# A change to a kernel

A Trainium2 kernel in raw Bass. Each change is traced through the code before it is run; then its result is given, and at the end why.

## The inputs

From the reference program:

~~~python
D_MODEL = 1024
BATCH = 1
SEQ = 256
DEPTH = 4
GRID_W = 64
CTX_LEN = 256
N_MIXERS = 3
EPS = 1e-6
NEG_INF = -1e30
ROPE_BASE = 10000.0
ADA_STD = 0.02
A_HEADS = 16
A_KV_HEADS = 4
A_HEAD_DIM = 64
A_WINDOW = 128
A_BLOCK = 128
A_WIDTH = A_HEADS * A_HEAD_DIM
A_KV_WIDTH = A_KV_HEADS * A_HEAD_DIM
A_IN = 2 * A_WIDTH + 2 * A_KV_WIDTH
B_HEADS = 8
B_NOPE = 128
B_ROPE = 64
B_VDIM = 128
B_Q_RANK = 256
B_KV_RANK = 128
B_BLOCK = 128
B_WIDTH = B_HEADS * B_VDIM
B_IN = B_Q_RANK + B_KV_RANK + B_ROPE + B_WIDTH
C_HEADS = 4
C_QK_DIM = 128
C_V_DIM = 256
C_QK_WIDTH = C_HEADS * C_QK_DIM
C_WIDTH = C_HEADS * C_V_DIM
C_CONV = 5
C_CHUNK = 128
C_IN = 2 * C_QK_WIDTH + 3 * C_WIDTH + 4 * C_HEADS
F_BIAS = 3.0
DEPTH_2 = 1
ATTN_HEADS = 8
ATTN_HD = 64
ATTN_WIDTH = ATTN_HEADS * ATTN_HD
DILATED_PATTERNS = ((128, 1), (512, 4), (2048, 16))
ATTN_BLOCK = 128
DN_HEADS = 4
DN_KD = 128
DN_VD = 128
DN_QK_WIDTH = DN_HEADS * DN_KD
DN_V_WIDTH = DN_HEADS * DN_VD
CONV_K = 4
DN_CHUNK = 64
def setup_inputs(seed=0):
    out = dict(first_inputs(seed))
    for name, value in second_inputs(seed + 1).items():
        if name != "x":
            out[name + "_2"] = value
    return out
def setup_inputs(seed=0):
    import zlib
    import numpy as np
    out = dict(_drawn_inputs(seed))
    spreads = {}
    factors = {'l0_sink': 8.0,
     'l1_g_qa': 3.266,
     'l3_sink': 8.0,
     'norm1_w_2': 4.444,
     'dt_bias_2': 4.01,
     'dn_norm_w_2': 7.798,
     'b_router_2': 64.0,
     'b1_2': 64.0,
     'b2_2': 64.0,
     'norm2_w_2': 8.0}
    for name, (base, spread) in spreads.items():
        noise = np.random.default_rng([zlib.crc32(name.encode()), seed]).standard_normal(out[name].shape)
        drawn = base * np.exp(spread * noise) if base else spread * noise
        out[name] = jnp.asarray(drawn.astype(out[name].dtype))
    for name, factor in factors.items():
        out[name] = (out[name] * factor).astype(out[name].dtype)
    return out
~~~

## The kernel

This version passes the check below. Parts that the changes do not touch are left out, as marked.

~~~python
from contextlib import ExitStack
import concourse.bass as bass
from concourse import mybir
F32 = mybir.dt.float32
I32 = mybir.dt.int32
U32 = mybir.dt.uint32
ALU = mybir.AluOpType
ACT = mybir.ActivationFunctionType
AX = mybir.AxisListType.X
P = 128
D = 1024
KT = D // P
LAT = 256
CTX = 256
TOK = LAT + CTX
TT = TOK // P
CH = 512
SLOTS = 3
EPS = 1e-6
NEG = -1e30
class Signal:
    def __init__(self, sem):
        self.sem, self.base = sem, 0
    def at(self, n):
        return self.base + n
    def passed(self, n):
        self.base += n
class Chain:
    def __init__(self, sem):
        self.sem, self.n = sem, 0
    def add(self, ins):
        self.n += 1
        return ins.then_inc(self.sem, 1)
# ... lines 34 to 36 left out
class WeightStream:
    def __init__(self, slots, landed, used):
        self.slots, self.landed, self.used = slots, landed, used
        self.chunks, self.first, self.issued = [], {}, 0
    def add(self, name, w, cuts=None):
        self.first[name] = len(self.chunks)
        rows, cols = w.shape
        kt = rows // P
        cuts = cuts or [*range(0, cols, CH * KT // kt), cols]
        for a, b in zip(cuts, cuts[1:]):
            self.chunks.append((w[:, a:b].rearrange("(k p) n -> p k n", p=P), kt))
# ... lines 48 to 51 left out
    def load_until(self, sp, end):
        while self.issued < min(len(self.chunks), end + SLOTS):
            n = self.issued
            if n >= SLOTS:
                sp.wait_ge(self.used.sem, n - SLOTS + 1)
            sp.dma_start(self.view(n), self.chunks[n][0]).then_inc(self.landed[n % SLOTS].sem, 16)
            self.issued += 1
# ... lines 59 to 100 left out
    at, n = {}, 0
    for k, v in tabs.items():
        at[k] = (n, n + v.shape[1])
        n += v.shape[1]
    return np.concatenate([np.asarray(v, np.float32) for v in tabs.values()], 1), at
VECTOR_ROWS = [
# ... lines 107 to 114 left out
def layers_and_experts_kernel(nc, t, consts_at, out):
    ctx = ExitStack()
    with ctx:
# ... lines 118 to 123 left out
        RING_N = SLOTS * KT * CH
        ARENA_N = 22656
        BIG = sb("BIG", [P, RING_N + ARENA_N])
        PW = sb("PW", [P, 4096])
# ... lines 128 to 141 left out
        class Arena:
            def __init__(self, at=0):
                self.at = at
            def take(self, *shape):
                n = 1
                for s in shape:
                    n *= s
                v = BIG[:, RING_N + self.at:RING_N + self.at + n]
                self.at += n
                assert self.at <= ARENA_N, self.at
                names = "abcd"[:len(shape)]
                return v.rearrange(f"p ({' '.join(names)}) -> p {' '.join(names)}",
                                   **dict(zip(names, shape))) if len(shape) > 1 else v
        YT = BIG[:, RING_N:RING_N + KT * TOK].rearrange("p (k t) -> p k t", k=KT)
        SQ = BIG[:, RING_N + KT * TOK:RING_N + 2 * KT * TOK].rearrange("p (k t) -> p k t", k=KT)
        PS = ctx.enter_context(nc.psum_tensor("PS", [P, 8, 512], F32))
# ... lines 158 to 164 left out
        for r, rows in enumerate(VECTOR_ROWS):
# ... lines 166 to 176 left out
        def bcast(name):
            return BC[:, bc_at[name][0]:bc_at[name][1]]
        landed = [sem(f"chunk_landed{i}") for i in range(SLOTS)]
        chunk_used = sem("chunk_used")
        ws = WeightStream(ring, landed, chunk_used)
        EARLY = 8
        ADA = ["l0_w_ada", "l1_w_ada", "l2_w_ada", "l3_w_ada", "w_ada_2"]
        for c in (0, 2, 1, 3):
            ws.add(f"l0_w_ada_{c}", t[ADA[0]][:, c * CH:(c + 1) * CH])
        for i in range(4):
# ... lines 187 to 189 left out
            elif i == 0:
                ws.add("l0_w_in", t["l0_w_in"][:, CH:])
                ws.first["l0_w_in"] -= 1
            else:
                ws.add(f"l{i}_w_in", t[f"l{i}_w_in"], [0, 448, 960, 1472] if i == 1 else None)
# ... lines 195 to 209 stand in the diff
        pool_chain = Chain(ctx.enter_context(nc.semaphore("pool_chain")))
        names = ("vectors_loaded first_loaded early_loaded0 early_loaded1 early_summed early_reduced tokens_loaded consts_loaded late_loaded transposed transposed_taken cond_ready squares_ready squares_added "
                 "square_sum_ready rms_ready inverse_ready rstd_ready scaled_ready tile_ready tile_taken rope_mixed rope_taken "
                 "scores_ready max_ready exp_ready scores_used probs_ready probs_turned turned_copied heads_ready "
                 "heads_taken rows_copied columns_ready columns_taken h_ready normed_ready residual_ready a_ready b_ready c_ready d_ready e_ready f_ready g_ready i_ready j_ready k_ready").split()
        S = {n: sem(n) for n in names}
        def at(name, n):
            return S[name].sem, S[name].at(n)
        def tile_signals(ends):
            said, n = [], 0
            for chunk in ends:
                n += chunk is None
# ... lines 222 to 232 stand in the diff
            def size(self, b):
                return self.starts[b + 1] - self.starts[b]
            def ring(self, j):
                l, c = self.job[j]
                return ws.first[f"l0_w_ada_{c}"] if l == 0 else ws.first[ADA[l]] + c
            def load(self, sp, j):
# ... lines 239 to 257 stand in the diff
                            dve.wait_ge(dve_chain.sem, self.mark[h])
                            ins = nc.vector.scalar_tensor_tensor(sums, w, COND[:, k, c:c + 1], sums, ALU.mult, ALU.add)
                        if k == KT - 1 and h == 1:
                            ins.then_inc(S["early_summed"].sem, 1)
                        else:
                            dve_chain.add(ins)
                            self.mark[h] = dve_chain.n
            def reduce(self, pe, j):
                pe.wait_ge(*at("early_summed", j + 1))
                for h in range(2):
                    row = 3 * j + (h if self.job[j][0] < 4 else 2)
                    for half in range(2):
                        g = 32 * (2 * h + half)
                        ins = nc.tensor.matmul(PS[g:g + 32, self.bank, 0:256], UNIT[:, 31 - row:63 - row],
                                               PART[:, j % 3, h, half * 256:half * 256 + 256], start=(j == 0),
                                               stop=(j == self.early - 1), tile_position=(0, g))
                ins.then_inc(S["early_reduced"].sem, 1)
            def last(self, b):
                return self.starts[b + 1] - 1
            def sums(self):
                return PS[:, self.bank, 0:256]
            def multiply(self, pe, j):
# ... lines 280 to 286 stand in the diff
                        g = 32 * (k % 2 * 2 + half)
                        ins = nc.tensor.matmul(PS[g:g + 32, self.bank, 0:256], COND[:, k, 27 - 3 * m:59 - 3 * m],
                                               w[:, k, half * 256:half * 256 + 256], start=(m == 0 and k < 2),
                                               stop=(j == self.last(b) and k >= KT - 2), tile_position=(0, g))
                ins.then_inc(chunk_used.sem, 1)
            def copy(self, act, b):
                if self.last(b) < self.early:
                    act.wait_ge(*at("early_reduced", self.early))
                else:
# ... lines 296 to 302 stand in the diff
                    ins = nc.tensor.matmul(self.sums()[:, q * n:(q + 1) * n].rearrange("p (h r) -> p h r", h=2),
# ... lines 304 to 310 stand in the diff
                while j < end:
                    l, c = self.job[j]
                    n = 1
                    while j + n < end and self.job[j + n] == (l, c + n):
                        n += 1
                    s = slice(2, 3) if l == 4 else slice(0, 2)
                    bias = col("b_ada_2" if l == 4 else f"l{l}_b_ada")[:, 4 * c:4 * (c + n)].rearrange("p (m h q) -> p q m h", h=2, q=2)
                    dst = modulation(l)[:, 4 * c:4 * (c + n), :].rearrange("p (m h q) s -> p q m h s", h=2, q=2)
                    for q in range(2):
                        ins = nc.vector.tensor_tensor(dst[:, q], turned[:, q, j - first:j - first + n, :, s],
                                                      bias[:, q].unsqueeze(3).to_broadcast([P, n, 2, s.stop - s.start]), ALU.add)
                        if j + n < end or q == 0:
                            dve_chain.add(ins)
                    j += n
                ins.then_inc(S["columns_taken"].sem, 1)
            def steps(self, slots):
# ... lines 327 to 335 left out
                for x, b in ends:
                    for n, step in enumerate(("copy", "turn", "take")):
                        at_slot[x + n].append((step, b))
                return at_slot
            def passed(self):
                for n in ("rows_copied", "columns_ready", "columns_taken"):
                    S[n].passed(self.batches)
# ... lines 343 to 349 stand in the diff
        def square(act, k, tok, sq):
            nc.scalar.activation(sq[:, k, tok], XT[:, k, tok], ACT.Square).then_inc(S["squares_ready"].sem, 1)
        def sum_squares(pe, tok, sums, sq):
            for k in range(KT):
                pe.wait_ge(*at("squares_ready", k + 1))
                ins = nc.tensor.matmul(sums, ones, sq[:, k, tok], start=(k == 0), stop=(k == KT - 1))
# ... lines 356 to 366 left out
        def root(act, sums, tok, nth=0):
            act.wait_ge(*at("square_sum_ready", nth + 1))
            nc.scalar.activation(RMS[:, tok], sums, ACT.Sqrt, bias=const("eps"), scale=1.0 / D).then_inc(S["rms_ready"].sem, 1)
# ... lines 370 to 381 left out
        def norm_rows(dve, tok, rows=range(KT)):
# ... lines 383 to 408 left out
        def first_tiles(pe, pending, tiles, product):
# ... lines 410 to 412 left out
            for s, tok in enumerate((LATENT, CONTEXT)):
                for j, streams, done in tiles:
                    if pending and tok is LATENT and j == 3:
                        sum_added(pe, CONTEXT, PS[:, 7, 0:LAT])
                    if s < streams:
# ... lines 418 to 423 left out
                        if s == streams - 1:
                            ins.then_inc(done[0], 1)
# ... lines 426 to 436 left out
        early = consts_at["eps"][1]
        mods = Modulations([(0, 0), (0, 2)], arena.take(256), 7, [2])
        w_first = BIG[:, RING_N + ARENA_N - KT * CH:].rearrange("p (k n) -> p k n", k=KT)
        with nc.Block() as block:
            @block.sync
            def _(sp):
                sp.dma_start(CONST[:, 0:early], t["consts"][:, 0:early]).then_inc(S["consts_loaded"].sem, 16)
# ... lines 444 to 447 left out
                sp.dma_start(w_first, t["l0_w_in"][:, 0:CH].rearrange("(k p) n -> p k n", p=P)).then_inc(S["first_loaded"].sem, 16)
                ws.load_until(sp, 1)
                sp.dma_start(BC[:], t["broadcast_row"].partition_broadcast(P)).then_inc(S["late_loaded"].sem, 16)
                sp.dma_start(CONST[:, early:], t["consts"][:, early:]).then_inc(S["late_loaded"].sem, 16)
# ... lines 452 to 516 left out
        def project_out(l, ot, streams):
            first = ws.first[f"l{l}_w_out"]
            tiles = [(s, m) for s in range(streams) for m in range(KT)]
            done, n_plain = tile_signals([first + m // 4 if s == streams - 1 and m % 4 == 3 else None for s, m in tiles])
            beside = streams == 2
            with nc.Block() as block:
# ... lines 523 to 530 left out
                def _(pe):
# ... lines 532 to 535 left out
                    for j, (s, m) in enumerate(tiles):
# ... lines 537 to 544 left out
                        ins.then_inc(done[j][0], 1)
# ... lines 546 to 553 left out
                def _(act):
# ... lines 555 to 559 left out
                    for j, (s, m) in enumerate(tiles):
                        act.wait_ge(*done[j])
# ... lines 562 to 614 left out
        def project_out_by_tokens(l, ot):
            first = ws.first[f"l{l}_w_out"]
            done, n_plain = tile_signals([first + m // 4 if m % 4 == 3 else None for m in range(KT)])
            with nc.Block() as block:
# ... lines 619 to 630 left out
                def _(pe):
                    for m in range(KT):
# ... lines 633 to 640 left out
                        ins.then_inc(done[m][0], 1)
# ... lines 642 to 656 left out
                def _(act):
# ... lines 658 to 660 left out
                    for m in range(KT):
                        act.wait_ge(*done[m])
# ... lines 663 to 701 left out
        def attention(units, scale, score, value, mask_of, sink, gate, together=True, mods=None, parts=1):
# ... lines 703 to 716 left out
            with nc.Block() as block:
# ... lines 718 to 721 left out
                def _(pe):
# ... lines 723 to 730 left out
                    def turn(i):
                        for h in range(2):
                            pe.wait_ge(*at("probs_ready", 2 * i + h + 1))
                            if i >= 1:
                                pe.wait_ge(*at("turned_copied", 2 * i + h - 1))
                            for j, kt in enumerate(units[i][2]):
                                ins = nc.tensor.transpose(PS[:, 4 + h, j * P:(j + 1) * P],
                                                          probs[:, i % 2, h, kt * P:(kt + 1) * P], ident)
                            ins.then_inc(S["probs_turned"].sem, 1)
# ... lines 740 to 770 left out
                def _(act):
# ... lines 772 to 784 left out
                    def copies(i):
# ... lines 786 to 788 left out
                        for h in range(2):
                            act.wait_ge(*at("probs_turned", 2 * i + h + 1))
                            nc.scalar.copy(turned[:, i % 2, h, 0:n], PS[:, 4 + h, 0:n]).then_inc(S["turned_copied"].sem, 1)
# ... lines 792 to 862 left out
        def window_layer(i, need_ctx):
# ... lines 864 to 866 left out
            qt, kt_, zt = a.take(8, TOK), a.take(2, TOK), a.take(8, TOK)
            keys = a.take(4, TOK)
# ... lines 869 to 879 stand in the diff
            qtok = TOK if need_ctx else LAT
            pending = i > 0
            ahead = 0 if pending else 1
            tiles = [("q", m, m // 4, m % 4 * P, qtok) for m in range(8)]
            tiles += [("k", m, 2, m * P, TOK) for m in range(2)] + [("v", m, 2, 256, 256) for m in range(TT)]
            tiles += [("z", m, 3 + m // 4, m % 4 * P, qtok) for m in range(8)]
            last = [j + 1 == len(tiles) or tiles[j + 1][2] != x[2] for j, x in enumerate(tiles)]
            done, n_plain = tile_signals([first + x[2] if e and x[2] >= ahead else None for x, e in zip(tiles, last)])
            roped = [j for j, x in enumerate(tiles) if x[0] in "qk"]
            with nc.Block() as block:
                @block.sync
                def _(sp):
# ... lines 892 to 897 left out
                    else:
# ... lines 899 to 903 left out
                        sp.wait_ge(*done[3])
# ... lines 905 to 915 left out
                def _(pe):
# ... lines 917 to 934 left out
                    else:
# ... lines 936 to 943 left out
                        for j in range(4):
                            half_tile(j, range(4, KT)).then_inc(done[j][0], 1)
                        pe.wait_ge(*at("late_loaded", 32))
                    for j, (kind, m, c, x, tok) in enumerate(tiles):
                        if j >= 4:
                            if tiles[j - 1][2] != c:
                                ws.wait(pe, first + c)
                            w = ws.view(first + c)
                            pe.wait_ge(*at("tile_taken", j - 3))
# ... lines 953 to 958 stand in the diff
                                    ops = w[:, k, x:x + P], HT[:, k, 0:tok]
                                ins = nc.tensor.matmul(PS[:, j % 4, 0:tok], *ops, start=(k == 0), stop=(k == KT - 1))
                            ins.then_inc(done[j][0], 1)
# ... lines 962 to 967 left out
                def _(act):
# ... lines 969 to 978 left out
                    for j, (kind, m, c, x, tok) in enumerate(tiles):
                        act.wait_ge(*done[j])
                        if kind == "z" and m == 0 and not pending:
                            act.wait_ge(*at("early_summed", 2))
# ... lines 983 to 988 stand in the diff
                        context_vector(dve)
                    else:
# ... lines 991 to 993 left out
                        dve.wait_ge(*at("columns_taken", 1))
# ... lines 995 to 999 left out
                    for n, j in enumerate(roped):
# ... lines 1001 to 1003 left out
                        mods.sum_rows(dve, x, x + sums_beside[n + 1])
                        x += sums_beside[n + 1]
                    for h in range(4):
                        src = kt_[64 * (h % 2):64 * (h % 2) + 64, h // 2, :]
# ... lines 1008 to 1013 stand in the diff
                S["normed_ready"].passed(KT)
                S["h_ready"].passed(2 * KT)
# ... lines 1016 to 1023 left out
            def score(h, u, k, out, part):
                half = slice(64 * h, 64 * h + 64)
                return nc.tensor.matmul(out, qt[half, u[0], u[1] * P:(u[1] + 1) * P], keys[half, u[0] // 2, k], start=True, stop=True)
            def value(u, h, kt):
                j = u[0] // 2
                return v[:, kt, j * 64:(j + 1) * 64], lambda bank: bank[64 * h:64 * h + 64, 0:P]
            def gate(u, bank):
                q = slice(u[1] * P, (u[1] + 1) * P)
                return HT[:, u[0], q], zt[:, u[0], q], bank[:, 0:P]
            units = [(m, q, [0, 1, 2, 3]) for m in range(8) for q in range(2)]
            if need_ctx:
                units += [(m, q, [2, 3]) for m in range(8) for q in (2, 3)]
# ... lines 1036 to 1042 stand in the diff
                project_out_by_tokens(i, HT)
        window_layer(0, True)
        def latent_layer():
            heads, nope, rot, rank_q, rank_kv = 8, 128, 64, 256, 128
            a = Arena()
            qn, qr, kn = a.take(heads, TOK), a.take(heads // 2, TOK), a.take(heads, TOK)
# ... lines 1049 to 1055 stand in the diff
            tiles += [("qr", m, c_uq) for m in range(4)] + [("qn", m, c_uq) for m in range(8)]
            tiles += [("kn", m, c_ukv) for m in range(8)] + [("v", m, c_ukv) for m in range(8)]
# ... lines 1058 to 1066 stand in the diff
                    add_squares(pool, CONTEXT)
                @block.tensor
                def _(pe):
# ... lines 1070 to 1094 left out
                    ws.wait(pe, c_in)
                    first_tiles(pe, True, [(j, 2, done[j]) for j in range(6)], latent_or_context)
                    for j, (kind, m, c) in enumerate(tiles):
# ... lines 1098 to 1124 left out
                        ins.then_inc(done[j][0], 1)
                        if kind == "z" and m == 2:
                            square_sums()
                            pe.wait_ge(*at("tile_taken", 6))
# ... lines 1129 to 1134 stand in the diff
                    for j, (kind, m, c) in enumerate(tiles):
                        act.wait_ge(*done[j])
                        o = PS[:, j if j < 6 else j % 4, :]
                        dst = {"low": lowrank[:, m % 3, :], "kpe": kpe, "z": zt[:, m, :], "qr": qr[:, m % 4, :], "qn": qn[:, m, :],
                               "kn": kn[:, m, :], "v": v[:, m // 2, m % 2 * 512:m % 2 * 512 + 512]}[kind]
                        if kind == "low":
                            nc.scalar.activation(sq[:, m, :], o, ACT.Square).then_inc(S["a_ready"].sem, 1)
                        if kind == "z" and m == 4:
# ... lines 1143 to 1156 stand in the diff
                        g = col("l1_g_kva") if m == 2 else col("l1_g_qa")[:, m:m + 1]
                        nc.vector.scalar_tensor_tensor(lowrank[:, m, :], lowrank[:, m, :], g, rstd[m // 2], ALU.mult,
                                                       ALU.mult).then_inc(S["scaled_ready"].sem, 1)
                    for n, j in enumerate(roped):
# ... lines 1161 to 1167 stand in the diff
                         ("scaled_ready", 3), ("rope_mixed", len(roped)), ("rope_taken", len(roped))):
                S[n].passed(k)
            ws.done = c_ukv + 1
            def score(h, u, k, out, part):
                head, q, half = 2 * u[0] + h, slice(u[1] * P, (u[1] + 1) * P), slice(64 * h, 64 * h + 64)
# ... lines 1173 to 1175 left out
            def value(u, h, kt):
                head = 2 * u[0] + h
                return v[:, kt, head * P:(head + 1) * P], lambda bank: bank[:, h * P:(h + 1) * P]
            def gate(u, bank):
                q, pair = slice(u[1] * P, (u[1] + 1) * P), slice(2 * u[0], 2 * u[0] + 2)
                return HT[:, pair, q], zt[:, pair, q], bank[:, 0:2 * P].rearrange("p (h q) -> p h q", h=2)
            units = [(m, q, [0, 1, 2, 3]) for m in range(4) for q in range(2)]
# ... lines 1183 to 1194 left out
        def memory_layer():
            H, DV = 4, 256
# ... lines 1197 to 1202 left out
            raw_at = a.at
# ... lines 1204 to 1206 left out
            zt = a2.take(8, TOK)
            c_in = ws.first["l2_w_in"]
# ... lines 1209 to 1211 left out
            def take(*shape):
                n = 1
                for x in shape:
                    n *= x
                v = SM[:, small[0]:small[0] + n]
                small[0] += n
                names = "abcd"[:len(shape)]
                return v if len(shape) == 1 else v.rearrange(f"p ({' '.join(names)}) -> p {' '.join(names)}",
                                                             **dict(zip(names, shape)))
# ... lines 1221 to 1228 left out
            tiles = [("qk", m, m // 4) for m in range(8)] + [("v", (c, m), 2 + c) for c in range(2) for m in range(TT)]
            tiles += [("o", (c, m), 4 + c) for c in range(2) for m in range(TT)]
# ... lines 1231 to 1239 stand in the diff
            with nc.Block() as block:
                @block.sync
                def _(sp):
                    ws.load_until(sp, c_in)
                    mods.load(sp, 0)
# ... lines 1245 to 1266 left out
                def _(pe):
                    def latent_or_context(j, k, t):
                        if j == 4 and k == 0:
                            ws.wait(pe, c_in + 1)
                        return nc.tensor.matmul(PS[:, j, t], ws.view(c_in + j // 4)[:, k, j % 4 * P:(j % 4 + 1) * P], HT[:, k, t],
                                                start=(k == 0), stop=(k == KT - 1))
                    ws.wait(pe, c_in)
                    first_tiles(pe, True, [(j, 2, done[j]) for j in range(6)], latent_or_context)
                    for j, (kind, m, c) in enumerate(tiles):
                        if j < 6:
                            continue
                        if tiles[j - 1][2] != c:
                            ws.wait(pe, c_in + c)
# ... lines 1280 to 1292 left out
                        ins.then_inc(done[j][0], 1)
# ... lines 1294 to 1298 left out
                        if kind == "o" and m == (1, 3):
                            pe.wait_ge(*at("columns_taken", 1))
# ... lines 1301 to 1306 left out
                def _(act):
                    context_scalar(act, 2)
                    for j, (kind, m, c) in enumerate(tiles):
                        act.wait_ge(*done[j])
# ... lines 1311 to 1326 left out
                    for n in range(TT):
                        act.wait_ge(*at("transposed", n + 1))
                        nc.scalar.copy(ktok[:, n, :, :], PS[:, 4 + n, :].rearrange("p (h d) -> p h d", h=H)).then_inc(
                            S["d_ready"].sem, 1)
                @block.vector
                def _(dve):
# ... lines 1333 to 1351 left out
                    dve.wait_ge(*done[-1])
# ... lines 1353 to 1374 left out
            with nc.Block() as block:
# ... lines 1376 to 1422 left out
                def _(dve):
# ... lines 1424 to 1432 left out
                    for g in range(8):
                        dve.wait_ge(*at("e_ready", g + 1))
                        bank = PS[:, 1 + g % 2, :].rearrange("p (c s) -> p c s", c=4)
# ... lines 1436 to 1440 left out
                        nc.vector.tensor_reduce(flat(umax)[:, 4 * g:4 * g + 4], bank, AX, ALU.max).then_inc(S["f_ready"].sem, 1)
# ... lines 1442 to 1470 left out
            dm, sq, sqt, ke = (take_pw(2, P) for _ in range(4))
# ... lines 1472 to 1474 left out
            units = [(j, d, h) for j in range(4) for d in range(2) for h in range(H)]
# ... lines 1476 to 1495 left out
            with nc.Block() as block:
# ... lines 1497 to 1500 left out
                def _(pe):
# ... lines 1502 to 1516 left out
                    for i, (j, d, h) in enumerate(units):
# ... lines 1518 to 1541 left out
                        nc.tensor.transpose(PS[:, 6, 0:P], sq[:, i % 2, :], ident).then_inc(S["probs_turned"].sem, 1)
# ... lines 1543 to 1546 left out
                def _(act):
# ... lines 1548 to 1555 left out
                    for i, (j, d, h) in enumerate(units):
# ... lines 1557 to 1576 left out
                        nc.scalar.copy(sqt[:, i % 2, :], PS[:, 6, 0:P]).then_inc(S["turned_copied"].sem, 1)
                        for m, k, bank in z_parts(i):
                            if k == KT - 1:
                                act.wait_ge(*z_done[m])
                                nc.scalar.activation(zt[:, m, :], PS[:, bank, :], ACT.Silu if m == KT - 1 else ACT.Copy).then_inc(
# ... lines 1582 to 1666 left out
            with nc.Block() as block:
# ... lines 1668 to 1671 left out
                def _(dve):
# ... lines 1673 to 1682 left out
                    nc.vector.reciprocal(ss, ss).then_inc(S["inverse_ready"].sem, 1)
                    dve.wait_ge(*at("rstd_ready", 1))
# ... lines 1685 to 1694 left out
                def _(act):
# ... lines 1696 to 1701 left out
                    act.wait_ge(*at("inverse_ready", 1))
                    nc.scalar.activation(rr, ss, ACT.Sqrt).then_inc(S["rstd_ready"].sem, 1)
                    act.wait_ge(*at("rstd_ready", 1))
# ... lines 1705 to 1709 left out
                def _(pe):
                    for k in range(KT):
                        on_scalar = sum(len(by_scalar[h]) for h in range(k // 2 + 1))
                        pe.wait_ge(*at("b_ready", TT * (k // 2 + 1) - on_scalar))
# ... lines 1714 to 1739 left out
        def lay_residual(n, tiles=range(4)):
# ... lines 1741 to 1743 left out
        def hybrid_mixer():
            H = 4
# ... lines 1746 to 1751 left out
            c_in = ws.first["w_in_2"]
            taps = col("conv_w_2").rearrange("p (j k) -> p j k", j=4)
            small = [0]
            def take(*shape):
                n = 1
                for x in shape:
                    n *= x
                v = SM[:, small[0]:small[0] + n]
                small[0] += n
                names = "abcd"[:len(shape)]
                return v if len(shape) == 1 else v.rearrange(f"p ({' '.join(names)}) -> p {' '.join(names)}",
                                                             **dict(zip(names, shape)))
# ... lines 1764 to 1784 left out
            done, n_plain = tile_signals([c_in + x[2] if e else None for x, e in zip(tiles, last)])
            with nc.Block() as block:
# ... lines 1787 to 1794 left out
                def _(pe):
# ... lines 1796 to 1801 left out
                    ws.wait(pe, c_in)
                    w = ws.view(c_in)
                    for k in range(KT):
                        pe.wait_ge(*at("h_ready", k + 1))
                        for j in range(4):
                            ins = nc.tensor.matmul(PS[:, j, 0:LAT], w[:, k, j * P:j * P + P], HT[:, k, 0:LAT], start=(k == 0), stop=(k == KT - 1))
                            if k == KT - 1:
                                ins.then_inc(done[j][0], 1)
                    for j, (kind, m, c) in enumerate(tiles):
                        if j < 4:
                            continue
                        if tiles[j - 1][2] != c:
                            ws.wait(pe, c_in + c)
# ... lines 1815 to 1826 left out
                        ins.then_inc(done[j][0], 1)
                        if j < 12:
                            k = j - 4
                            pe.wait_ge(*at("squares_ready", k + 1))
                            if k >= 2:
                                pe.wait_ge(*at("inverse_ready", k - 1))
# ... lines 1833 to 1844 left out
                def _(act):
                    nc.scalar.activation(token_root[:, 0:2], PS[:, 4:6, 0], ACT.Sqrt, bias=const("eps"), scale=1.0 / D).then_inc(
                        S["rms_ready"].sem, 1)
                    act.wait_ge(*at("f_ready", 1))
                    nc.scalar.activation(token_root[:, 2:4], token_square, ACT.Sqrt, bias=const("eps"), scale=1.0 / D).then_inc(
# ... lines 1850 to 1852 left out
                    for j, (kind, m, c) in enumerate(tiles):
                        act.wait_ge(*done[j])
# ... lines 1855 to 1868 left out
                                nc.scalar.activation(norms[:, k, :], norms[:, k, :], ACT.Sqrt).then_inc(S["rstd_ready"].sem, 1)
# ... lines 1870 to 1915 left out
                        nc.vector.reciprocal(norms[:, k, :], norms[:, k, :]).then_inc(S["inverse_ready"].sem, 1)
# ... lines 1917 to 2124 left out
            with nc.Block() as block:
# ... lines 2126 to 2172 left out
                        nc.scalar.activation(rr[:, 4 * n:4 * n + 4], rs[:, 4 * n:4 * n + 4], ACT.Sqrt).then_inc(S["rstd_ready"].sem, 1)
                @block.vector
                def _(dve):
# ... lines 2176 to 2180 left out
                    def invert(n, squared):
                        half = rs[:, 4 * n:4 * n + 4]
                        dve.wait_ge(*at("squares_ready", squared))
                        dve_chain.link(dve, nc.vector.tensor_scalar(half, half, 1.0 / P, EPS, ALU.mult, ALU.add))
                        nc.vector.reciprocal(half, half).then_inc(S["inverse_ready"].sem, 1)
# ... lines 2186 to 2206 left out
            def score(h, u, k, out, part):
                half = slice(64 * h, 64 * h + 64)
                return nc.tensor.matmul(out, aq[half, u[0], u[1] * P:(u[1] + 1) * P], ak[half, u[0], k], start=True, stop=True)
            def value(u, h, kt):
                head = 2 * u[0] + h
                return av[:, kt, head * 64:head * 64 + 64], lambda bank: bank[64 * h:64 * h + 64, 0:P]
            def gate(u, bank):
                return mixed[:, u[0], u[1] * P:(u[1] + 1) * P], None, bank[:, 0:P]
            units = [(m, q, list(range(q + 1))) for m in range(4) for q in range(2)]
# ... lines 2216 to 2218 left out
        def routed_experts():
            E, K, SLOT, F = 32, 4, 64, 1024
# ... lines 2221 to 2224 left out
            def take(buf, at, *shape):
                n = 1
                for x in shape:
                    n *= x
                v = buf[:, at[0]:at[0] + n]
                at[0] += n
                names = "abcd"[:len(shape)]
                return v if len(shape) == 1 else v.rearrange(f"p ({' '.join(names)}) -> p {' '.join(names)}",
                                                             **dict(zip(names, shape)))
# ... lines 2234 to 2271 left out
            used = ctx.enter_context(nc.semaphore("expert_chunk_used"))
# ... lines 2273 to 2284 left out
            done, n_plain = tile_signals([None, None, None, first, None, None, None, first + 1])
            with nc.Block() as block:
# ... lines 2287 to 2290 left out
                def _(sp):
# ... lines 2292 to 2319 left out
                    for n in range(2):
                        for g in range(2):
                            half = slice(g * 512, g * 512 + 512)
# ... lines 2323 to 2391 left out
                def _(pe):
# ... lines 2393 to 2412 left out
                    ins.then_inc(S["rstd_ready"].sem, 1)
# ... lines 2414 to 2437 left out
                    nc.tensor.matmul(PS[:, 6, E:2 * E], const("before"), sel[:, 0, :], start=True, stop=True)
                    nc.tensor.matmul(PS[:, 6, 2 * E:3 * E], const("before"), sel[:, 1, :], start=True, stop=False)
# ... lines 2440 to 2545 left out
                    load = pe.value_load(plan[0:1, 1:2], min_val=0, max_val=E - 1)
# ... lines 2547 to 2550 left out
                    load = pe.value_load(plan[0:1, 2:3], min_val=0, max_val=E - 1)
# ... lines 2552 to 2561 left out
                    with pe.Fori(3, n) as i:
                        load = pe.value_load(plan[0:1, bass.ds(i, 1)], min_val=0, max_val=E - 1)
# ... lines 2564 to 2572 left out
                def _(dve):
# ... lines 2574 to 2579 left out
                    nc.vector.reciprocal(token_rstd, token_rms).then_inc(S["inverse_ready"].sem, 1)
# ... lines 2581 to 2709 left out
                    load = load_of(1)
# ... lines 2711 to 2780 left out
def kernel(**inputs):
# ... lines 2782 to 2792 left out
    rows = [_np.concatenate([inputs[name].reshape(k, P) for name, k in r]) for r in VECTOR_ROWS]
# ... lines 2794 to 2803 left out
    table, at = constant_tables()
# ... lines 2805 to 2810 left out
~~~

## The check

Each version is built for the chip and then run in the instruction-level simulator with its race detector on. The run must end, and the outputs must be finite and agree with the reference within bounds. A version can fail by a data race, a semaphore race, a deadlock, NaN or inf, wrong values, a read of memory that it has not written, or a refusal by the build. The simulator fills memory that was never written with NaN and refuses most reads of bytes that still belong to an earlier tile.

## Change 1, to the kernel above

~~~diff
--- before.py
+++ after.py
@@ -195,15 +195,13 @@
             if i == 1:
                 ws.add("l1_w_uq", t["l1_w_uq"])
                 ws.add("l1_w_ukv", t["l1_w_ukv"])
-            if i == 0:
-                ws.add(ADA[2], t[ADA[2]])
             ws.add(f"l{i}_w_out", t[f"l{i}_w_out"])
         ws.add("w_in_2", t["w_in_2"][:, 1536:3072])
         for part in (slice(3584, 3592), slice(0, 1536), slice(3072, 3584)):
             ws.add("w_in_2_rest", t["w_in_2"][:, part])
         ws.add("w_out_2", t["w_out_2"])
         ws.first["end"] = len(ws.chunks)
-        BESIDE = {0: [(l, c) for l in range(3) for c in range(4 if l == 0 else 0, 6)], 2: [(3, c) for c in range(6)] + [(4, c) for c in range(8, 12)],
+        BESIDE = {0: [(0, 4), (0, 5)] + [(1, c) for c in range(6)], 1: [(2, c) for c in range(6)], 2: [(3, c) for c in range(6)] + [(4, c) for c in range(8, 12)],
                   3: [(4, c) for c in range(8)]}
         dve_chain = Chain(ctx.enter_context(nc.semaphore("dve_chain")))
         act_chain = Chain(ctx.enter_context(nc.semaphore("act_chain")))
@@ -222,11 +220,11 @@
                 said.append(at("tile_ready", n) if chunk is None else (chunk_used.sem, chunk + 1))
             return said, n
         class Modulations:
-            def __init__(self, job, rows, bank, sizes, early=0, places=None):
+            def __init__(self, job, rows, bank, sizes, early=0, places=None, before=0):
                 self.job, self.rows, self.bank = job, rows, bank
                 self.early, self.places, self.mark = early, places, [0, 0]
                 self.starts = [sum(sizes[:b]) for b in range(len(sizes) + 1)]
-                self.batches = len(sizes)
+                self.batches, self.before = len(sizes), before
             def place(self, j):
                 b = max(x for x in range(self.batches) if self.starts[x] <= j)
                 return b, j - self.starts[b]
@@ -239,19 +237,20 @@
                 l, c = self.job[j]
                 if j >= 2:
                     sp.wait_ge(*at("early_summed", j - 1))
-                sp.dma_start(self.places[j], t[ADA[l]][:, c * CH:(c + 1) * CH].rearrange("(k p) n -> p k n", p=P)).then_inc(
-                    S[f"early_loaded{j % 2}"].sem, 16)
+                w = t[ADA[l]][:, c * CH:(c + 1) * CH].rearrange("(k p) n -> p k n", p=P)
+                for half in range(2):
+                    sp.dma_start(self.places[j][half], w[:, 4 * half:4 * half + 4, :]).then_inc(S[f"early_loaded{j % 2}"].sem, 16)
             def sum_rows(self, dve, a, b):
                 for x in range(a, b):
                     j, k = x // KT, x % KT
                     two = self.job[j][0] < 4
                     if k == 0:
-                        dve.wait_ge(*at(f"early_loaded{j % 2}", 16 * (j // 2 + 1)))
+                        dve.wait_ge(*at(f"early_loaded{j % 2}", 32 * (j // 2 + 1)))
                         if j >= 3:
                             dve.wait_ge(*at("early_reduced", j - 2))
                     for h in range(2) if two else [k % 2]:
                         sums = PART[:, j % 3, h, :]
-                        w, c = self.places[j][:, k, :], 27 + (h if two else 2)
+                        w, c = self.places[j][k // 4][:, k % 4, :], 27 + (h if two else 2)
                         if k == 0 or (k == 1 and not two):
                             ins = nc.vector.tensor_scalar(sums, w, COND[:, k, c:c + 1], None, ALU.mult)
                         else:
@@ -280,7 +279,7 @@
                 chunk, (b, m) = self.ring(j), self.place(j)
                 ws.wait(pe, chunk)
                 if m == 0 and b >= 1:
-                    pe.wait_ge(*at("columns_taken", b))
+                    pe.wait_ge(*at("columns_taken", self.before + b))
                 w = ws.view(chunk)
                 for k in range(KT):
                     for half in range(2):
@@ -296,7 +295,7 @@
                     act.wait_ge(chunk_used.sem, self.ring(self.last(b)) + 1)
                 nc.scalar.copy(self.rows, self.sums()).then_inc(S["rows_copied"].sem, 1)
             def turn(self, pe, b):
-                pe.wait_ge(*at("rows_copied", b + 1))
+                pe.wait_ge(*at("rows_copied", self.before + b + 1))
                 which = const("halves").rearrange("p (h r) -> p h r", h=2)[:, :, 0:3 * self.size(b)]
                 n = 6 * self.size(b)
                 for q in range(2):
@@ -304,7 +303,7 @@
                                            self.rows[:, q * P:(q + 1) * P], which, start=True, stop=True)
                 ins.then_inc(S["columns_ready"].sem, 1)
             def take(self, dve, b):
-                dve.wait_ge(*at("columns_ready", b + 1))
+                dve.wait_ge(*at("columns_ready", self.before + b + 1))
                 first, end = self.starts[b], self.starts[b + 1]
                 turned = self.sums()[:, 0:12 * self.size(b)].rearrange("p (q h m s) -> p q m h s", q=2, h=2, m=self.size(b))
                 j = first
@@ -343,7 +342,10 @@
                 for n in ("early_summed", "early_reduced"):
                     S[n].passed(self.early)
                 for n in ("early_loaded0", "early_loaded1"):
-                    S[n].passed(8 * self.early)
+                    S[n].passed(16 * self.early)
+        def chunk_place(x, y=None):
+            y = x + 4 * CH if y is None else y
+            return [BIG[:, RING_N + z:RING_N + z + 4 * CH].rearrange("p (k n) -> p k n", k=4) for z in (x, y)]
         def modulation(l):
             return MOD[:, l, :].rearrange("p (m s) -> p m s", s=1 if l == 4 else 2)
         LATENT, CONTEXT, ALL = slice(0, LAT), slice(LAT, TOK), slice(0, TOK)
@@ -869,11 +871,10 @@
             v = a.take(TT, 256)
             tmp = a.take(LAT)
             rows = a.take(256)
-            places = [BIG[:, RING_N + x:RING_N + x + KT * CH].rearrange("p (k n) -> p k n", k=KT) for x in (a.at, ARENA_N - KT * CH)]
-            places = [places[j % 2] for j in range(EARLY)]
+            places = [chunk_place(a.at), chunk_place(ARENA_N - KT * CH)] * (EARLY // 2)
             if i == 0:
-                places[1] = zt
-            mods = Modulations(BESIDE[i], rows, 7, [EARLY, 6] if i == 0 else [EARLY], EARLY, places)
+                places[1] = [zt[:, 0:4, :], zt[:, 4:8, :]]
+            mods = Modulations(BESIDE[i], rows, 7, [EARLY], EARLY, places, before=0 if i else 1)
             mods_high = Modulations([(0, 1), (0, 3)], rows, 7, [2])
             sums_beside = [10, 0, 0, 3] + [4] * 6 + [0] if i == 0 else [3, 0, 0, 3, 3, 3, 3, 8, 8, 3, 0]
             reduced_behind = [6, 11, 16, 19] if i == 0 else [9, 12, 16, 20]
@@ -953,6 +954,8 @@
                             if j == 8:
                                 pe.wait_ge(*at("h_ready", KT if pending else 2 * KT))
                             for k in range(KT):
+                                if j == len(tiles) - 1 and k == KT // 2:
+                                    mods.turn(pe, 0)
                                 if kind == "v":
                                     ops = HT[:, k, m * P:(m + 1) * P], w[:, k, x:x + tok]
                                 else:
@@ -983,6 +986,8 @@
                         dst = {"q": qt, "k": kt_, "v": v, "z": zt}[kind][:, m, 0:tok]
                         nc.scalar.activation(dst, PS[:, j % 4, 0:tok], ACT.Silu if kind == "z" else ACT.Copy).then_inc(
                             S["tile_taken"].sem, 1)
+                        if j == reduced_behind[-1]:
+                            mods.copy(act, 0)
                 @block.vector
                 def _(dve):
                     if pending:
@@ -1008,6 +1013,8 @@
                         dve_chain.add(nc.vector.tensor_copy(keys[0:64, h, :], src))
                         dve_chain.add(nc.vector.tensor_copy(keys[64:128, h, :], src))
                     mods.sum_rows(dve, x, KT * EARLY)
+                    mods.take(dve, 0)
+            mods.passed()
             if pending:
                 norm_passed(2, pending)
             else:
@@ -1036,7 +1043,7 @@
             def masked(u):
                 x = P - u[1] * P
                 return (x, window[:, u[1], x:x + P]) if u[1] < 2 else None
-            attention(units, 64 ** -0.5, score, value, masked, bcast(f"l{i}_sink"), gate, mods=mods)
+            attention(units, 64 ** -0.5, score, value, masked, bcast(f"l{i}_sink"), gate)
             if need_ctx:
                 project_out(i, HT, 2)
             else:
@@ -1049,7 +1056,7 @@
             kpe, v, zt = a.take(TOK), a.take(TT, heads * P), a.take(8, TOK)
             lowrank, sq, tmp = a.take(3, TOK), a.take(3, TOK), a.take(LAT)
             rstd = [PW[:, 0:TOK], PW[:, TOK:2 * TOK]]
-            rinv = [PW[:, 2 * TOK:3 * TOK], PW[:, 3 * TOK:4 * TOK]]
+            rinv = [zt[:, 6, :], zt[:, 7, :]]
             c_in, c_uq, c_ukv = ws.first["l1_w_in"], ws.first["l1_w_uq"], ws.first["l1_w_ukv"]
             tiles = [("low", m, c_in) for m in range(3)] + [("kpe", 0, c_in)]
             tiles += [("z", m, c_in + 1 + m // 4) for m in range(8)]
@@ -1058,9 +1065,22 @@
             last = [j + 1 == len(tiles) or tiles[j + 1][2] != x[2] for j, x in enumerate(tiles)]
             done, n_plain = tile_signals([x[2] if e else None for x, e in zip(tiles, last)])
             roped = [j for j, x in enumerate(tiles) if x[0] in ("kpe", "qr")]
+            over_qn, over_kn, over_v = chunk_place(0), chunk_place(8 * TOK + 4 * TOK), chunk_place(21 * TOK)
+            split = chunk_place(16 * TOK, 33 * TOK)
+            mods = Modulations(BESIDE[1], sq[:, 0, 0:256], 7, [6], 6, [over_v, split, over_v, over_qn, over_kn, over_v])
+            behind = [7, 10, 25]
             with nc.Block() as block:
                 @block.sync
                 def _(sp):
+                    ws.load_until(sp, c_in)
+                    for j in range(3):
+                        mods.load(sp, j)
+                    ws.load_until(sp, c_in + 1)
+                    sp.wait_ge(*done[5])
+                    mods.load(sp, 3)
+                    mods.load(sp, 4)
+                    ws.load_until(sp, c_in + 2)
+                    mods.load(sp, 5)
                     ws.load_until(sp, c_ukv + 1)
                 @block.gpsimd
                 def _(pool):
@@ -1129,6 +1149,13 @@
                             rope(0)
                         if j - 1 in roped[1:]:
                             rope(roped.index(j - 1))
+                        if j in behind:
+                            if j == behind[0]:
+                                pe.wait_ge(*at("inverse_ready", 2))
+                            for x in range(2):
+                                mods.reduce(pe, 2 * behind.index(j) + x)
+                        if j == behind[-1] + 5:
+                            mods.turn(pe, 0)
                 @block.scalar
                 def _(act):
                     context_scalar(act, 1)
@@ -1143,14 +1170,25 @@
                             for n in range(2):
                                 act.wait_ge(*at("inverse_ready", n + 1))
                                 nc.scalar.activation(rstd[n], rinv[n], ACT.Sqrt).then_inc(S["rstd_ready"].sem, 1)
+                            act.wait_ge(*at("early_summed", 2))
+                        if (kind, m) in (("kn", 0), ("v", 0)):
+                            act.wait_ge(*at("early_summed", 5 if kind == "kn" else 6))
+                        if kind == "z" and m == 6:
+                            act.wait_ge(*at("rstd_ready", 2))
+                        if (kind, m) == ("qn", 0):
+                            act.wait_ge(*at("early_summed", 4))
                         nc.scalar.activation(dst, o, ACT.Silu if kind == "z" else ACT.Copy).then_inc(S["tile_taken"].sem, 1)
+                        if j == behind[-1] + 1:
+                            mods.copy(act, 0)
                 @block.vector
                 def _(dve):
                     context_vector(dve)
+                    mods.sum_rows(dve, 0, 22)
                     for n, width in enumerate((rank_q, rank_kv)):
                         dve.wait_ge(*at("b_ready", n + 1))
                         dve_chain.link(dve, nc.vector.tensor_scalar(rinv[n], PS[:, 6 + n, :], 1.0 / width, EPS, ALU.mult, ALU.add))
                         nc.vector.reciprocal(rinv[n], rinv[n]).then_inc(S["inverse_ready"].sem, 1)
+                    mods.sum_rows(dve, 22, 33)
                     dve.wait_ge(*at("tile_taken", 3))
                     for m in range(3):
                         dve.wait_ge(*at("rstd_ready", 1 + m // 2))
@@ -1161,7 +1199,12 @@
                         kind, m, _ = tiles[j]
                         dve.wait_ge(*at("tile_taken", j + 1))
                         rope_turn(dve, kpe if kind == "kpe" else qr[:, m, :], n, tmp)
+                        if n == 0:
+                            mods.sum_rows(dve, 33, 41)
+                    mods.sum_rows(dve, 41, 48)
+                    mods.take(dve, 0)
             norm_passed(2, True)
+            mods.passed()
             S["tile_ready"].passed(n_plain)
             S["tile_taken"].passed(len(tiles))
             for n, k in (("a_ready", 3), ("b_ready", 2), ("inverse_ready", 2), ("rstd_ready", 2),
@@ -1231,9 +1274,7 @@
             tiles += [("g", 0, 6)]
             last = [j + 1 == len(tiles) or tiles[j + 1][2] != x[2] for j, x in enumerate(tiles)]
             done, n_plain = tile_signals([c_in + x[2] if e else None for x, e in zip(tiles, last)])
-            def as_chunk(x):
-                return BIG[:, RING_N + x:RING_N + x + KT * CH].rearrange("p (k n) -> p k n", k=KT)
-            over_logd, over_og, over_raw = (as_chunk(x) for x in (raw_at + 8 * 2 * (LAT + 4), raw_at - TT * D, raw_at))
+            over_logd, over_og, over_raw = (chunk_place(x) for x in (raw_at + 8 * 2 * (LAT + 4), raw_at - TT * D, raw_at))
             mods = Modulations(BESIDE[2], ktok.rearrange("p a h t -> p (a h t)")[:, 0:256], 7, [10], 10,
                                [over_logd, over_og] + [over_logd, over_raw] * 4)
             behind = [10, 13, 16, 18, 20]
~~~

### Trace

1. Hunks in order.
   - Stream: six `ADA[2]` chunks leave; `BESIDE` moves layer 2's six jobs to key 1.
   - `Modulations`: new `before`, added in `multiply`, `turn`, `take`.
   - `load`/`sum_rows`: two half DMAs per job, waits of 32 per job, places are pairs.
   - `passed`: 16 per early job. `chunk_place` is new.
   - `window_layer`: `[EARLY]` batches, copy/turn/take inside the projection block (bank 7, `rows`), `mods.passed()` there, attention without `mods`.
   - `latent_layer`: `rinv` moves to `zt[6]`, `zt[7]`; six early jobs over `v`, `kn`/`zt`, `qn`, `kn`; extra waits; bank 7; `sq[:, 0, 0:256]` as rows.
   - `memory_layer`: places through `chunk_place`.

2. Stream. `ADA[2]` has 6*1024/2 = 3072 columns, so 6 chunks of 512. Six is a multiple of `SLOTS`, so every later chunk keeps its slot. Only `ring` reads `ws.first[ADA[l]]` in printed lines, through `multiply` and `copy`, and every job of the new lists except `mods_high` (l = 0) and the first block's pair is early. What attention's unseen loader does with `ws.done` is left out.

3. Half loads. Can the count be met by the wrong bytes? Job 0 issues two DMAs of 16 on `early_loaded0`; `sum_rows` waits 32, which needs both full increments. Job 2 uses the same semaphore, but `sp.wait_ge(*at("early_summed", j - 1))` holds it until job 0 is summed, after that wait has passed. Job 4 waits for 96. The Trainium skill's DMA page warns of two DMAs sharing a semaphore; here the waiter wants the total of all in flight, so that hazard does not arise. `passed`: 8 jobs are 4 per semaphore, 128 = 16*8; 6 jobs 96; 10 jobs 160. All agree.

4. Indexing. Row k reads `places[j][k // 4][:, k % 4, :]`: k=0 half 0 row 0, k=5 half 1 row 1, k=7 half 1 row 3. The load writes rows 4*half to 4*half+3. Each view is [P,4,512], as is `zt[:, 0:4, :]` in layer 0.

5. `before` in layer 0. `mods_high` takes rows_copied, columns_ready and columns_taken 1; `mods` then waits for 2 in `turn` and `take`. Its `copy` waits for `early_reduced` 8, which comes from PE after `mods_high.turn`, so `rows` is not overwritten while PE reads it. Does the base advance by 2? `mods.passed()` adds one; the `else` branch that would pass `mods_high` is left out. Layer 3 has `before=0` and no high batch.

6. Window block order. There are 22 tiles, j 0..21. Layer 0: PE reduces jobs 6,7 behind j=19 and needs early_summed 8; DVE reaches them after the ropes and key copies, which depend on tiles up to 9. ACT copies bank 7 after tile 19. PE tile 20 wants tile_taken 17, tile 21 wants 18, both taken before the copy. At k=4 of tile 21 PE waits for the copy, then turns into bank 7; the open group is in bank 21%4=1, so `start=True` clears another bank. Layer 3: copy after 20, turn in 21, the same result. DVE takes last. `MOD` l=0 c=4,5 and l=1 are written before the block ends and `project_out` starts. No cycle.

7. Latent arena in units of 512: qn 0-8, qr 8-12, kn 12-20, kpe 20-21, v 21-29, zt 29-37, lowrank 37-40, sq 40-43, tmp 43-43.5. YT is 0-8 and SQ 8-16. Places: over_v 21-29, split 16-20 with 33-37 (kn[4..7], zt[4..7]), over_qn 0-8, over_kn 12-20. The first loads avoid YT and SQ. Jobs 3 and 4 touch YT and SQ, and follow `sp.wait_ge(*done[5])`. Its number: None entries j=0,1,2,4,5 give tile_ready 5, a PE tile that has consumed all of HT in both streams. Context norm bodies are left out, but HT complete implies their squares were summed.

8. Reuse between jobs. Job 2 over job 0: early_summed 1. Job 4 over the first half of job 1: early_summed 3. Job 5 over job 2: early_summed 4. Each closes.

9. Results over places. Does ACT wait before each write? zt[4] (j=8): early_summed 2. qn 0 (j=16): 4. kn 0 (j=24): 5. v 0 (j=32): 6. zt 0..3 lie at 29-33, outside all places; qr at 8-12 also. These close.

10. `rinv` in zt[6], zt[7] overlaps job 1's second half. DVE runs `sum_rows(dve, 0, 22)` first: jobs 0 and 1 and six rows of job 2, so the landed bytes are read before `rinv` is written, and the `dve_chain` waits in job 2's rows cover those reads. ACT reads them for Sqrt, and at z m=6 waits `rstd_ready` 2 before writing zt[6]. `PART` needs 3*2*512 = 3072 columns; its place is left out, though PW less the 1024 columns of `rstd` is exactly 3072, consistent with the move.

11. Bank 7 in latent. `rinv[1]` reads PS bank 7; PE waits inverse_ready 2 at j=7 before reduce 0. Main tiles use banks 0..5 and later j%4. The rope's bank is in left-out lines; window ropes already run among bank 7 reduces.

12. Deadlock in latent. SP: c_in+3 needs chunk_used c_in+1, done[3]; then done[5]; load 3 (summed 2), load 4 (summed 3), c_in+4 needs done[7], load 5 (summed 4). DVE rows 22..32: job 3 needs early_reduced 1, job 4 early_reduced 2, both from PE j=7 after inverse_ready 2, which DVE gave earlier. Job 4's load needs only job 2, finished at row 23. Row 40 (job 5) needs early_reduced 3, PE j=10, which needs summed 3 and 4, given at row 31. PE tile 10 needs tile_taken 7 and no scaling. DVE scales before PE's tile 12.

13. Later: the last seven rows follow rope 4, which needs tile 15; PE j=25 then waits summed 5 and 6. ACT at kn 0 needs 5, reached in rows 33..40. ACT copies after j=26; PE at j=30 needs tile_taken 27, which tile 26 gives before the copy. Turn, then take. Rows sit in sq[0], last read by PE at j=6. No cycle appears.

14. Values. `take` for six (2,c) jobs is one run, n=6; for layer 0, runs of 2 and 6 with `j - first` offsets. Layer 2's columns are ready before latent's output projection. l<4 jobs write all four 32-row groups, so `copy` reads only written PSUM. `memory_layer` keeps its addresses.

15. Weighing: no printed line fails. The riskiest access is `rinv` in zt[6:8] over job 1's landed half, closed by `sum_rows(dve, 0, 22)` and `act.wait_ge(*at("rstd_ready", 2))`. The remaining doubt is in unseen lines: attention's loader, rope banks, `PART`, and context data between 16 and 29. The forecast is a pass.

Verdict before the run: it passes the check (chance of passing: 82 in 100).

### Result

The version passed the check. It also gave the right result on a Trainium2 chip.

## Why change 1 passed

A near version failed with a data race:

~~~text
PsumBankConflict: PSUM bank conflict (core 0): DVE READ(PS) and the earlier PE WRITE(PS) both use PSUM bank 7, partitions 0-31, and nothing orders them: the earlier instruction is PE instruction #278 and engine DVE is only synchronized with PE instructions through #277.
Prior Instruction I-560 :  PE Matmult wait:S[early_summed]>=6 out=[dt.float32@PS_set+3584:[[4096, 32], [1, 256]]] in=[dt.float32@PW_set+3072:[[4096, 128], [1, 256]], dt.float32@UNIT_set+16:[[63, 128], [1, 32]]] start_tensor_calc=False stop_tensor_calc=False tile_size=(128, 32) tile_position=(0, 0) 
[cut]
~~~

From that version to this one (the hunks that bear on the fault; 2 others are left out):

~~~diff
--- before.py
+++ after.py
@@ -221,9 +221,9 @@
             return said, n
         class Modulations:
-            def __init__(self, job, rows, bank, sizes, early=0, places=None):
+            def __init__(self, job, rows, bank, sizes, early=0, places=None, before=0):
                 self.job, self.rows, self.bank = job, rows, bank
                 self.early, self.places, self.mark = early, places, [0, 0]
                 self.starts = [sum(sizes[:b]) for b in range(len(sizes) + 1)]
-                self.batches = len(sizes)
+                self.batches, self.before = len(sizes), before
             def place(self, j):
                 b = max(x for x in range(self.batches) if self.starts[x] <= j)
@@ -296,5 +296,5 @@
                 nc.scalar.copy(self.rows, self.sums()).then_inc(S["rows_copied"].sem, 1)
             def turn(self, pe, b):
-                pe.wait_ge(*at("rows_copied", b + 1))
+                pe.wait_ge(*at("rows_copied", self.before + b + 1))
                 which = const("halves").rearrange("p (h r) -> p h r", h=2)[:, :, 0:3 * self.size(b)]
                 n = 6 * self.size(b)
@@ -304,5 +304,5 @@
                 ins.then_inc(S["columns_ready"].sem, 1)
             def take(self, dve, b):
-                dve.wait_ge(*at("columns_ready", b + 1))
+                dve.wait_ge(*at("columns_ready", self.before + b + 1))
                 first, end = self.starts[b], self.starts[b + 1]
                 turned = self.sums()[:, 0:12 * self.size(b)].rearrange("p (q h m s) -> p q m h s", q=2, h=2, m=self.size(b))
@@ -875,5 +875,5 @@
             if i == 0:
                 places[1] = [zt[:, 0:4, :], zt[:, 4:8, :]]
-            mods = Modulations(BESIDE[i], rows, 7, [EARLY], EARLY, places)
+            mods = Modulations(BESIDE[i], rows, 7, [EARLY], EARLY, places, before=0 if i else 1)
             mods_high = Modulations([(0, 1), (0, 3)], rows, 7, [2])
             sums_beside = [10, 0, 0, 3] + [4] * 6 + [0] if i == 0 else [3, 0, 0, 3, 3, 3, 3, 8, 8, 3, 0]
~~~

The easiest place to break is bank 7 in the layer 0 block. `mods_high` and `mods` share that bank, `rows` and the handshake semaphores. `mods_high` uses the first count of each semaphore. With `before=0 if i else 1`, `turn` waits for `rows_copied` 2 and `take` for `columns_ready` 2.

The near version waited for `b + 1`, which is 1 and was already met. The message names a DVE read of bank 7 against a PE write that waits `S[early_summed]>=6`. That is the `reduce` of job 5: `3 * 5 + 0` gives row 15 and `UNIT` offset 31 - 15 = 16, as printed. Stop is False, so it is not the last job of its set; with base 0 the block is layer 0.

DVE was ordered only through PE #277. This fits `dve.wait_ge(*at("early_reduced", j - 2))` for job 7, which covers jobs 0 to 4. The DVE read is likely `mods.take(dve, 0)`; the message does not print it.

The deciding rule comes from the code: a wait on a shared count must exceed what an earlier user has posted. The PSUM page also says that two engines on one bank and quadrant must be ordered. Now the second `columns_ready` follows the turn, which follows `copy`, which waits for `early_reduced` 8.

The trace in hindsight. The forecast was right. Step 5 decided it: it gives the first count to `mods_high` and has `turn` and `take` wait for 2, though it never says what a wait for 1 would allow. The near message settles the doubt over `PART` in step 10: job 5 reads `PW_set+3072`, which is base 1024 plus 2 * 1024, so `PART` starts right after `rstd` and does not meet `rinv`. The pass settles for the simulator the doubts over attention's loader, the rope banks and the context data. The base of `mods_high` in step 5, the tile_taken counts in steps 12 and 13, and the last read of `sq[0]` in step 13 rest on left-out lines.

To carry over. When a second batch of work moves into a block where another object already posts to the same semaphores and uses the same PSUM bank, recount each wait from the block's base and check that the other object's increments cannot meet it.
